# A change to a kernel

A Trainium2 kernel in raw Bass. Each change is traced through the code before it is run; then its result is given, and at the end why.

## The inputs

From the reference program:

~~~python
D_MODEL = 1024
BATCH = 1
SEQ = 512
DEPTH = 1
CHUNK = 64
N_PREV_CHUNKS = 8
BAND_CHUNKS = N_PREV_CHUNKS + 1
N_HEADS = 16
HEAD_DIM = 64
D_ATTN = N_HEADS * HEAD_DIM
D_CONV = D_MODEL
CONV_WIDTH = 3
MAX_REL = 256
D_FF = 4 * D_MODEL
N_BRANCHES = 2
EPS = 1e-6
NEG_INF = -1e30
DEPTH_2 = 2
F32 = jnp.float32
N_MIXERS = 4
GRID_W = 64
MEM_LEN = 256
NORM_EPS = 1e-6
ATT_HEADS = 16
ATT_KV_HEADS = 4
ATT_HEAD_DIM = D_MODEL // ATT_HEADS
ATT_Q_W = ATT_HEADS * ATT_HEAD_DIM
ATT_KV_W = ATT_KV_HEADS * ATT_HEAD_DIM
ROPE_THETA = 10000.0
WINDOW = 128
ATT_BLOCK = 128
NA_ROWS_MAX = 8
NA_COLS = 16
NA_QCOLS = 16
NA_KCOLS = NA_QCOLS + NA_COLS
X_HEADS = 4
X_HEAD_DIM = 128
X_W = X_HEADS * X_HEAD_DIM
HG_KEY_DIM = 128
HG_HEADS = D_MODEL // HG_KEY_DIM
HG_VAL_DIM = D_MODEL // HG_HEADS
HG_W = HG_HEADS * HG_KEY_DIM
HG_CHUNK = 16
SSM_INNER = 2 * D_MODEL
SSM_HEAD_DIM = 64
SSM_HEADS = SSM_INNER // SSM_HEAD_DIM
SSM_GROUPS = 8
SSM_HEADS_PER_GROUP = SSM_HEADS // SSM_GROUPS
def setup_inputs(seed=0):
    out = dict(first_inputs(seed))
    for name, value in second_inputs(seed + 1).items():
        if name != "x":
            out[name + "_2"] = value
    return out
def setup_inputs(seed=0):
    import zlib
    import numpy as np
    out = dict(_drawn_inputs(seed))
    spreads = {}
    factors = {'q_norm_g': 8.0,
     'k_norm_g': 8.0,
     'conv_b': 4.901,
     'b_gate': 8.0,
     'mem_norm_g_2': 4.602,
     'a_sink_2': 8.0,
     'b_lb_logits_2': 60.632,
     'ffn_conv_b_2': 4.283,
     'b_norm_g_2': 8.0}
    for name, (base, spread) in spreads.items():
        noise = np.random.default_rng([zlib.crc32(name.encode()), seed]).standard_normal(out[name].shape)
        drawn = base * np.exp(spread * noise) if base else spread * noise
        out[name] = jnp.asarray(drawn.astype(out[name].dtype))
    for name, factor in factors.items():
        out[name] = (out[name] * factor).astype(out[name].dtype)
    return out
~~~

## The kernel

This version passes the check below. Parts that the changes do not touch are left out, as marked.

~~~python
import itertools
from contextlib import ExitStack
import numpy as np
import concourse.bass as bass
from concourse import mybir
F32 = mybir.dt.float32
F32R = mybir.dt.float32r
ALU = mybir.AluOpType
ACT = mybir.ActivationFunctionType
P = 128
T = 512
D = 1024
# ... lines 13 to 26 left out
MEM = 256
KV_HEADS = 4
X_HEADS = 4
FF2 = 2816 // P
HG_HEADS, HG_CHUNK = 8, 16
CHUNKS = T // HG_CHUNK
BLOCK_CHUNKS = P // HG_CHUNK
TOKENS = ["q0", "q1", "k0", "k1", "v0", "v1"]
# ... lines 35 to 47 left out
for _name, _n in [
    ("norm1_g", 8), ("norm2_g", 8), ("q_g", 1), ("k_g", 1), ("conv_w", 24), ("conv_b", 8), ("b_gate", 16),
    ("norm_g", 64), ("mem_g", 8), ("lb_logits", 32), ("b_norm_g", 8), ("ffn_w", 2 * 3 * FF2), ("ffn_b", 2 * FF2),
# ... lines 51 to 83 left out
def place_accumulators(stages, names):
    last, turn = {}, 0
    for name in names:
        st = stages[name]
        st.banks, st.before = [], []
        for c in range(MEM // P if name.startswith("memv") else st.cbs):
# ... lines 90 to 96 left out
            st.banks.append(bank)
            st.before.append(None if extra else last.get(bank))
# ... lines 99 to 104 left out
    def wait(self):
        if self.last is not None:
            self.eng.wait_ge(*self.last)
    def __call__(self, ins, sem=None):
        sem = self.own if sem is None else sem
# ... lines 110 to 121 left out
class Unit:
    def __init__(self, q, k, width, bias, scale, sink, v, out_part, out_cols, last, dst, bank, blocks, at=0, heads_bias=None):
        self.q, self.k, self.width, self.bias, self.scale, self.sink = q, k, width, bias, scale, sink
# ... lines 125 to 127 left out
def build(nc, stream, x_in, mem_in, consts_in, rope_in, params_in, masks_in, ext_in, out):
# ... lines 129 to 138 left out
    with ExitStack() as ctx:
        def sem(name):
            return ctx.enter_context(nc.semaphore(name))
# ... lines 142 to 170 left out
        ffn_tmp = sb("ffn_tmp", [2, T], at)
# ... lines 172 to 181 left out
        rstd = ar("rstd", [T], 56)
# ... lines 183 to 204 left out
        mem_k = [ar(f"mem_k{i}", [X_HEADS, MEM], 80 + 8 * i) for i in range(2)]
        mem_v = [ar(f"mem_v{i}", [MEM // P, X_HEADS * P], 84 + 8 * i) for i in range(2)]
        o2 = ar("o2", [12, T], 0)
        o_lo2 = ar("o_lo2", [12, T], 0, F32R)
        o_hi2 = ar("o_hi2", [12, T], 24, F32R)
        o_hi3 = Joined(ar("o_hi_x", [X_HEADS - 1, T], 84, F32R), X_HEADS - 1,
                       Joined(ar("o_hi_x3", [1, T], 24, F32R), 1, sb("o_hi_heads", [HG_HEADS, T], 80 * KB, F32R)))
# ... lines 212 to 214 left out
        xq = ar("xq", [X_HEADS, T], 48)
# ... lines 216 to 224 left out
        hg_in = [ar(f"hg_in{i}", [5, T], 24 + 10 * i) for i in range(2)]
# ... lines 226 to 242 left out
        def param(name, i=0):
            c = PARAM_COLS[name]
            return params[:, c + i:c + i + 1]
# ... lines 246 to 248 left out
        ps_o = ctx.enter_context(nc.psum_tensor("ps_o", [P, T], F32))
# ... lines 250 to 267 left out
        banks = [*acc, *ps_s, ps_o, ps_t]
# ... lines 269 to 288 left out
        sq_ready = sem("sq_ready")
# ... lines 290 to 314 left out
        o_taken = sem("o_taken")
        o_copied = sem("o_copied")
        last_made = sem("last_made")
        last_taken = sem("last_taken")
        last_sum = sem("last_sum")
        last_pre = sem("last_pre")
        last_root = sem("last_root")
        last_rstd = sem("last_rstd")
        last_scaled = [sem(f"last_scaled{i}") for i in range(2)]
        last_gained = sem("last_gained")
        gain_made = sem("gain_made")
        gain_taken = sem("gain_taken")
        last_turned = sem("last_turned")
        last_x = sem("last_x")
        eps_made = sem("eps_made")
        o_hi_made = sem("o_hi_made")
        gate_ready = sem("gate_ready")
        conv_ready = sem("conv_ready")
        qk_ready = sem("qk_ready")
        rope_ready = sem("rope_ready")
        gelu_ready = sem("gelu_ready")
        hg_sig = sem("hg_sig")
        hg_key = [sem(f"hg_key{d}") for d in range(2)]
        hg_silu_q = sem("hg_silu_q")
        hg_silu_g = sem("hg_silu_g")
        hg_ln = sem("hg_ln")
        hg_cum = sem("hg_cum")
        hg_exp = sem("hg_exp")
        hg_rest = sem("hg_rest")
        hg_rest_exp = sem("hg_rest_exp")
        hg_k = [sem(f"hg_k{d}") for d in range(2)]
        hg_st = sem("hg_st")
        hg_ket = sem("hg_ket")
        hg_s = sem("hg_s")
        hg_ke = sem("hg_ke")
        hg_u = sem("hg_u")
# ... lines 351 to 357 stand in the diff
        stored = sem("stored")
        units1, units_win, units_x = [], [], [[], []]
        for pair in range(HEADS // 2):
            for t, parity in itertools.product(range(BLOCKS), range(2)):
                h, off = 2 * pair + parity, HEAD_DIM * parity
                cols, last = slice(t * P, (t + 1) * P), parity == 1 and t == BLOCKS - 1
                units1.append(Unit(
                    q=qk[off:off + HEAD_DIM, pair, cols], k=qk[off:off + HEAD_DIM, DT + pair, 0:(t + 1) * P],
                    width=(t + 1) * P, bias=toeplitz[:, parity, T - (t + 1) * P:T], scale=1.0, sink=None,
                    v=[v_tok1[:, b, h * HEAD_DIM:(h + 1) * HEAD_DIM] for b in range(t + 1)],
                    out_part=off, out_cols=(t * P, (t + 1) * P), last=last, dst=o_all[:, pair, :],
                    bank=SCORE_BANKS[2 * (t % 2) + parity], blocks=range(t + 1), heads_bias=(h, t == 0)))
                kv = 2 * (h // 8) + parity
                lo, hi = max(0, t - 1), min(BLOCKS, t + 2)
                m = CONST_COLS["win_mask"] + (lo - t + 1) * P
                units_win.append(Unit(
                    q=q_win[off:off + HEAD_DIM, pair, cols], k=k_win[off:off + HEAD_DIM, kv // 2, lo * P:hi * P],
                    width=(hi - lo) * P, bias=consts[:, m:m + (hi - lo) * P], scale=1.0, sink=(param("sink", h), small["neg_sink"][:, h:h + 1], h),
                    v=[v_win[:, b, kv * HEAD_DIM:(kv + 1) * HEAD_DIM] for b in range(lo, hi)],
                    out_part=off, out_cols=(t * P, (t + 1) * P), last=last, dst=o2[:, pair, :],
                    bank=SCORE_BANKS[2 * (t % 2) + parity], blocks=range(lo, hi)))
        for layer in range(2):
            for h in range(X_HEADS):
                for t in range(BLOCKS):
                    units_x[layer].append(Unit(
                        q=xq[:, h, t * P:(t + 1) * P], k=mem_k[layer][:, h, :], width=MEM, bias=small["zero"][:].to_broadcast([P, MEM]),
                        scale=float(P) ** -0.5, sink=None, v=[mem_v[layer][:, b, h * P:(h + 1) * P] for b in range(MEM // P)],
                        out_part=0, out_cols=(t * P, (t + 1) * P), last=t == BLOCKS - 1,
                        dst=o2[:, h + (0 if layer else DT), :], bank=SCORE_BANKS[t // 2], blocks=range(MEM // P), at=t % 2 * MEM))
        CONV_TILES = stages["conv"].cbs * DT // len(units1)
        conv_turn = lambda c: ((c + 1) * DT - 1) // CONV_TILES + 1
        XQ_FIRST = 13
        X_FIRST = len(units_win)
        SIDE = [("a_in", XQ_FIRST * DT, -2, [3, 3, 2, 2, 1, 2, 1, 1, 1, 2, 1, 1, 1, 1, 1, 1]), ("memk0", 0, 14, [3, 3, 2] * 4),
                ("memv0", 0, 26, [1, 1, 1, 1, 1, 1, 2] * 2), ("memk1", 0, 40, [3, 3, 2] * 4), ("memv1", 0, 52, [1, 1, 2] * 4)]
        side_at, side_end = {}, {}
        for name, i, turn_, counts in SIDE:
            for count in counts:
                for _ in range(count):
                    side_at.setdefault(turn_, []).append((name, i))
# ... lines 398 to 400 left out
        after = lambda turn_: turn_ + (turn_ % TURN != TURN - 1)
# ... lines 402 to 438 left out
                    sp.dma_start(w_raw[:, s, :], stream[bass.ds(it * RING + s, 1)].rearrange("a p n -> p (a n)"))\
                        .then_inc(loaded[s], 16)
            for b in range(BLOCKS):
                for first in (0, DT // 2):
                    cols, tiles = slice(b * P, (b + 1) * P), slice(first, first + DT // 2)
                    sp.wait_ge(last_x, 2 * b + first // (DT // 2) + 1)
                    sp.dma_start(out[:, tiles, cols], x_res[:, tiles, cols]).then_inc(stored, 16)
            sp.wait_ge(stored, 16 * 2 * BLOCKS)
        @block.gpsimd
        def _(pool):
            def split(slot):
                s = slot % RING
                pool.wait_ge(loaded[s], 16 * (slot // RING + 1))
                raw = w_raw[:, s, :]
                hi = w_hi[:, s, :, :].rearrange("p t n -> p (t n)")
                lo = w_lo[:, s, :, :].rearrange("p t n -> p (t n)")
                if slot in ACT_SLOTS:
                    hi_done, first = act_hi, 2 * (slot - ACT_SLOTS[0])
                else:
                    hi_done, first = hi_made, 2 * (slot - len(ACT_SLOTS) * (slot > ACT_SLOTS[0]))
                    for half in (slice(0, D // 2), slice(D // 2, D)):
                        nc.gpsimd.tensor_copy(hi[:, half], raw[:, half]).then_inc(hi_made, 1)
                parts = 2 if slot < 2 else 4
                for i in range(parts):
                    part = slice(i * D // parts, (i + 1) * D // parts)
                    end = i + 1 == parts or 2 * (i + 1) == parts
                    pool.wait_ge(hi_done, first + 1 + 2 * i // parts)
                    nc.gpsimd.tensor_tensor(lo[:, part], raw[:, part], f32(hi[:, part]), ALU.subtract).then_inc(
                        low_quarter if not end else split_made if i + 1 == parts else low_half, 1)
            nc.gpsimd.memset(small["zero"][:], 0.0).then_inc(zero_made, 1)
            pool.wait_ge(zero_made, 1)
            held = {stages["b_out"].first_slot + 6: (hg_chain, HG_HEADS)}
            for name, tiles in {"ffn_in0": 4 * DT, "b_in": 5 * DT, "ffn_in1": 6 * DT}.items():
                held[stages[name].first_slot + 4] = (h_ready, tiles + 2)
            for slot in range(n_slots):
# ... lines 474 to 479 stand in the diff
            t_free = []
            def out_free():
                if n["copied"]:
                    pe.wait_ge(o_copied, n["copied"])
                if n["o"]:
                    pe.wait_ge(o_taken, n["o"])
            def take_t(sem_, value):
                if t_free:
                    pe.wait_ge(*t_free[0])
                t_free[:] = [(sem_, value)]
            def three_passes(st, ps, s, t, x_hi, x_lo, k, cols, done=1):
                hi, lo = w_hi[:, s, t, :], w_lo[:, s, t, :]
                nc.tensor.matmul(ps, hi, x_hi[:, k, 0:cols], start=(k == 0), stop=False)
                nc.tensor.matmul(ps, hi, x_lo[:, k, 0:cols], start=False, stop=False)
                mm = nc.tensor.matmul(ps, lo, x_hi[:, k, 0:cols], start=False, stop=(k == st.kt - 1))
                if t == SLOT_TILES - 1 and done:
                    mm.then_inc(slot_done, done)
            def bank_free(st, c):
                if st.before[c] is not None:
                    before, i = st.before[c]
                    pe.wait_ge(before.free, i + 1)
                elif st.name == "conv":
                    pe.wait_ge(stages["v1"].free, c + 3)
                elif st.name == "gate":
                    pe.wait_ge(s_used, n["unit"])
                elif c == BANKS and st.name not in ("a_out", "b_out"):
                    pe.wait_ge(s_used, n["unit"])
                    out_free()
            def products(st, c, x_hi, x_lo, ready=None):
                bank_free(st, c)
                for k in range(st.kt):
                    tile = c * st.kt + k
                    if tile % SLOT_TILES == 0:
                        pe.wait_ge(split_made, st.first_slot + tile // SLOT_TILES + 1)
                    if ready is not None:
# ... lines 515 to 570 left out
            def sum_square(i, tiles, ones, cols=T, sq=square):
# ... lines 572 to 574 left out
                pe.wait_ge(sq_ready, n["sq"] + 1)
# ... lines 576 to 606 left out
            def attention(units, p, p_t, also, begun=False):
# ... lines 608 to 625 left out
                def weigh(turn_):
# ... lines 627 to 636 left out
                    for at, (lane, b, i) in enumerate(order):
# ... lines 638 to 640 left out
                        mm = nc.tensor.matmul(
                            ps_o[g[0].out_part:g[0].out_part + rows, g[first].out_cols[0]:g[end - 1].out_cols[1]].rearrange("p (u n) -> p u n", n=P),
# ... lines 643 to 721 left out
            for _ in range(WARM):
                nc.tensor.matmul(ps_o[:, 0:P], small["zero"][:].to_broadcast([P, P]), small["zero"][:].to_broadcast([P, P]), start=True, stop=True)
# ... lines 724 to 752 left out
            def gain_rows(then, half):
                lead_block = GAIN_LEADS[half]
                bank_free(then, lead_block)
                for i in range(DT // 2):
                    mm = nc.tensor.matmul(banks[then.banks[lead_block]][:, i * P:(i + 1) * P],
                                          param("norm_g", 56 + half * DT // 2 + i).to_broadcast([P, P]), const("ident"), start=True, stop=True)
                mm.then_inc(gain_made, 1)
            def last_block(st, x_hi, x_lo, sq, then):
# ... lines 761 to 778 left out
                for b in range(BLOCKS):
                    mm = nc.tensor.matmul(ps_o[:, b * P:(b + 1) * P], rstd[:, b:b + 1].to_broadcast([P, P]), const("ident"),
# ... lines 781 to 831 left out
            def conv_mlp(layer):
# ... lines 833 to 850 left out
                last_block(st, hid_hi, hid_lo, ffn_tmp, stages["b_in"])
# ... lines 852 to 901 left out
            for turn_, steps in side_at.items():
                for name, i in steps:
                    also[turn_].append(lambda name=name, i=i: side_step(name, i))
# ... lines 905 to 908 left out
            also[X_FIRST - 1].append(mem_ready)
# ... lines 910 to 915 left out
            for k, turn_ in enumerate(A_OUT_TURNS):
                also[X_FIRST + turn_].append(lambda k=k: out_lead(k))
# ... lines 918 to 931 left out
            def head_in(h, j):
                if h < HG_HEADS:
                    first = (X_HEADS + 5 * h) * DT
# ... lines 935 to 940 left out
                else:
                    for k in [(0, 1), (2, 3), (4, 5), (6, 7, 8), ()][j]:
                        out_lead(k)
                        if k == 4:
                            head_sum(HG_HEADS - 2)
# ... lines 946 to 960 left out
            first = X_HEADS * DT
# ... lines 962 to 965 left out
            pe.wait_ge(st.free, X_HEADS + 2)
# ... lines 967 to 997 left out
                else:
                    pe.wait_ge(hg_s, 5 * h + 2)
                    level(2, ps_s[1])
                    pe.wait_ge(hg_s, 5 * h + 3)
                    own(1, ps_s[0])
            def head_keys(h, d):
                take_t(hg_ke, 2 * h + d + 1)
                for b in range(BLOCKS):
                    mm = nc.tensor.transpose(ps_t[:, b * P:(b + 1) * P], hg_block_k[d][:, b * P:(b + 1) * P], const("ident"))
                mm.then_inc(hg_ket, 1)
            def head_updates(h, d):
                bank = ps_s[1 - d]
                pe.wait_ge(v_ready, v0 + h + 1)
                pe.wait_ge(hg_s, 5 * h + 4 + d)
                pe.wait_ge(hg_ke, 2 * h + d + 1)
                for b in range(BLOCKS - 1):
                    src = b + d
                    mm = nc.tensor.matmul(bank[:, b * P:(b + 1) * P], [hg_ke_f, hg_ke_b][d][:, src, :], hg_v[:, src, :],
                                          start=True, stop=True)
                mm.then_inc(hg_u, 1)
            def head_sum(h):
                take_t(hg_log, h + 1)
                pe.wait_ge(sq_ready, n["sq"] + 1)
                nc.tensor.matmul(ps_t[:], const("ones"), ffn_tmp[:, 0, :], start=True, stop=True).then_inc(sq_used, 1)
                n["sq"] += 1
            def head_out(h):
                pe.wait_ge(hg_chain, h + 1)
                out_free()
                for b in range(BLOCKS):
                    cols = slice(b * P, (b + 1) * P)
                    parts = [(hg_v[:, b, :], hg_ke_f[:, b, :])]
                    if b:
                        parts.append((hg_state_f[:, b - 1, :], hg_qb_f[:, cols]))
                    if b < BLOCKS - 1:
                        parts.append((hg_state_b[:, b, :], hg_qb_b[:, cols]))
                    for i, (left, right) in enumerate(parts):
# ... lines 1034 to 1039 stand in the diff
                if h:
                    head_updates(h - 1, 0)
                    head_updates(h - 1, 1)
                head_in(h + 1, 1)
                if h:
                    head_out(h - 1)
                transpose_v(st, X_HEADS + 5 * h + 1, hg_in[h % 2][:, 1, :])
                head_in(h + 1, 2)
                if h == 0:
                    head_in(1, 3)
                head_scores(h, 0)
                head_keys(h, 0)
                if h:
                    head_in(h + 1, 3)
                else:
                    head_in(1, 4)
                head_scores(h, 1)
                head_keys(h, 1)
                if h:
                    head_in(h + 1, 4)
                head_scores(h, 2)
            st = stages["b_out"]
            lead_tiles, early = BANKS * st.kt, st.kt - 1
            out_lead(9)
            head_updates(HG_HEADS - 1, 0)
            head_updates(HG_HEADS - 1, 1)
            out_lead(10)
            head_out(HG_HEADS - 1)
            block_tiles(st, lead_tiles, lead_tiles + 3, o_hi3, o_lo2)
            head_sum(HG_HEADS - 1)
            block_tiles(st, lead_tiles + 3, lead_tiles + early, o_hi3, o_lo2, done=0)
            out_last_lead(11, 1 + early // SLOT_TILES)
            block_tiles(st, lead_tiles + early, lead_tiles + st.kt, o_hi3, o_lo2)
            mixer_out(st, o_hi3, stages["ffn_in1"], BANKS + 1)
            conv_mlp(1)
        squared_heads = []
        @block.scalar
        def _(act):
            n = {"sq": 0, "y": 0, "rms": 0, "unit": 0, "rstd": 0, "x": 0, "next": 0}
            def squared(src, cols=T, sq=square):
# ... lines 1080 to 1082 left out
                nc.scalar.activation(sq[:, n["sq"] % bufs, 0:cols], src, ACT.Square).then_inc(sq_ready, 1)
                n["sq"] += 1
            def post_norm(st, sq=square):
# ... lines 1086 to 1099 left out
                root(n["y"], 1.0 / D, small["eps_d"][:], BLOCKS, summed=y_sum)
            def root(sums, scale, eps, cols=T, dst=rms, summed=sq_used):
# ... lines 1102 to 1104 left out
                nc.scalar.activation(dst[:, 0:cols], ps_t[:, 0:cols], ACT.Sqrt, scale=scale, bias=eps).then_inc(rms_ready, 1)
                n["rms"] += 1
            def x_half(i, gain, dst=None):
                nc.scalar.activation(h_hi[:, i, :] if dst is None else dst, x_res[:, i, :], ACT.Copy, scale=gain(i)).then_inc(x_hi_made, 1)
# ... lines 1109 to 1115 left out
            def x_root():
                root(n["x"] // DT, 1.0 / D, small["eps_d"][:], summed=x_summed)
            def attention(units, p, p_t, also, between=None):
                u0 = n["unit"]
                def exps(i):
# ... lines 1121 to 1125 left out
                    nc.scalar.activation(part, part, ACT.Exp, scale=-1.0,
# ... lines 1127 to 1158 left out
                def out_of(j):
                    if units[2 * j + 1].last:
                        act.wait_ge(pv_done, u0 + 2 * j + 2)
                        nc.scalar.activation(units[2 * j + 1].dst, ps_o[:], ACT.Copy).then_inc(o_copied, 1)
# ... lines 1163 to 1179 left out
            for part, (first, end) in enumerate(zip(X_CUTS[:-1], X_CUTS[1:])):
# ... lines 1181 to 1183 left out
                for i in range(first, end):
                    nc.scalar.activation(h_hi[:, i, :], x_res[:, i, :], ACT.Copy, scale=param("norm1_g", i)).then_inc(x_hi_made, 1)
# ... lines 1186 to 1188 left out
            nc.scalar.activation(small["eps_tok"][:], small["rms_tok"][:], ACT.Square, scale=(HEAD_DIM * EPS) ** 0.5).then_inc(eps_made, 1)
# ... lines 1190 to 1200 left out
            def take_tokens(i):
                g, b = divmod(i, BLOCKS)
                act.wait_ge(qk_turned, i + 1)
                nc.scalar.activation(qk[:, BANKS * g:BANKS * (g + 1), b * P:(b + 1) * P], ps_t[:].rearrange("p (c n) -> p c n", n=P),
                                     ACT.Copy, scale=param("q_g") if g < 2 else small["k_g8"][:]).then_inc(qk_ready, 1)
            def take_values(g):
                for b in range(BLOCKS):
                    act.wait_ge(*token_made(BLOCKS * g + b))
                    nc.scalar.activation(v_tok1[:, b, T * (g - 4):T * (g - 3)], token_bank[BLOCKS * g + b][:], ACT.Copy,
                                         scale=small["rstd_tok"][:, b:b + 1]).then_inc(stages[TOKENS[g]].free, 1)
# ... lines 1211 to 1221 left out
            nc.scalar.activation(small["lb_exp"][:], small["lb_exp"][:], ACT.Exp).then_inc(setup_act, 1)
            attention(units1, probs, probs_t, {}, lambda: take_values(5))
            for c in range(2 * DT):
                act.wait_ge(stages["gate"].free, c + 1)
                nc.scalar.activation(gates[:, c, :], gates[:, c, :], ACT.Tanh, scale=0.5,
                                     bias=small["half_gate_b"][:, c:c + 1]).then_inc(gate_ready, 1)
            st, gain = stages["out"], lambda i: param("norm2_g", i)
# ... lines 1229 to 1247 left out
            def gelus(layer):
                for i in range(FF2):
                    act.wait_ge(conv_ready, layer * FF2 + i + 1)
                    t_ = ffn_tmp[:, i % 2, :]
# ... lines 1252 to 1257 left out
            def next_input(gain, summed=True, after_first=None):
# ... lines 1259 to 1271 left out
                else:
                    root(n["sq"], 1.0 / D, small["eps_d"][:])
            for i in range(DT):
                act.wait_ge(stages["down1"].free, i + 1)
                x_half(i, lambda i: param("norm_g", i))
# ... lines 1277 to 1282 left out
            root(n["x"] // DT, 1.0 / D, small["eps_d"][:], MEM + 2, summed=x_summed)
            quarter, st = HEAD_DIM // 2, stages["a_in"]
            for i in range(10):
# ... lines 1286 to 1289 left out
                for a in range(0, P, quarter):
                    b = a + quarter if a % HEAD_DIM == 0 else a - quarter
                    nc.scalar.activation(ps_s[i % 2][a:a + quarter, :], banks[st.banks[i]][b:b + quarter, :], ACT.Copy,
                                         scale=-size if b > a else size).then_inc(rope_half, 1)
            def mem_halves(tiles):
                for i in tiles:
                    nc.scalar.activation(mem_hi[:, i, :], mem[:, i, :], ACT.Copy, scale=param("mem_g", i)).then_inc(x_hi_made, 1)
            def take_memory(layer):
                st_ = stages[f"memv{layer}"]
                act.wait_ge(slot_done, st_.first_slot + st_.slots)
                for b in range(MEM // P):
                    nc.scalar.activation(mem_v[layer][:, b, :], banks[st_.banks[b]][:], ACT.Copy,
                                         scale=small["rstd_mem"][:, MEM + b:MEM + b + 1]).then_inc(st_.free, 1)
            also = {2 * i: lambda i=i: mem_halves([i]) for i in range(DT)}
            for layer in range(2):
                also[after(side_done(f"memv{layer}", 0))] = lambda layer=layer: take_memory(layer)
            attention(units_win + units_x[0], probs2, probs2_t, also)
            post_norm(stages["a_out"])
            next_input(lambda i: param("norm_g", 16 + i))
            gelus(0)
            post_norm(stages["ffn_out0"], sq=ffn_tmp)
            next_input(lambda i: param("norm_g", 32 + i))
            st = stages["b_in"]
            v0 = 2
            def head_act(h, j, func, done):
                if 0 <= h < HG_HEADS:
                    act.wait_ge(st.free, X_HEADS + 5 * h + j + 1)
                    t_ = hg_in[h % 2][:, j, :]
                    nc.scalar.activation(t_, t_, func).then_inc(done, 1)
            def head_gates(h):
                head_act(h, 0, ACT.Silu, hg_silu_q)
                head_act(h - 1, 4, ACT.Silu, hg_silu_g)
            def head_sigmoids(h):
                for j in (2, 3):
                    head_act(h, j, ACT.Sigmoid, hg_sig)
            def head_logs(h):
                for d in range(2):
                    i = 8 * d + h
                    f_ = hg_in[h % 2][:, 2 + d, :]
                    act.wait_ge(hg_key[d], h + 1)
                    nc.scalar.activation(f_, f_, ACT.Ln, scale=small["one_less"][:, i:i + 1],
                                         bias=small["lower"][:, i:i + 1]).then_inc(hg_ln, 1)
            def head_square(h):
                act.wait_ge(hg_o, h + 1)
                squared(ps_o[:], sq=ffn_tmp[:, 0:1, :])
# ... lines 1335 to 1350 stand in the diff
                    act.wait_ge(hg_u, 2 * h - 1 + d)
                nc.scalar.activation([hg_ke_f, hg_ke_b][d][:].rearrange("p b n -> p (b n)"), ps_t[:], ACT.Copy).then_inc(hg_ke, 1)
            def head_forget(h):
                if h == HG_HEADS:
                    return
                for d, key in enumerate([hg_key_f, hg_key_b]):
                    i = 8 * d + h
                    act.wait_ge(hg_sig, 2 * h + d + 1)
                    if h:
                        act.wait_ge(hg_k[d], h)
                    nc.scalar.activation(key[:], hg_in[h % 2][:, 2 + d, :], ACT.Identity, scale=small["less_one"][:, i:i + 1],
                                         bias=small["one_less"][:, i:i + 1]).then_inc(hg_key[d], 1)
            def head_rest(h, d):
                act.wait_ge(hg_rest, 2 * h + d + 1)
                end, near, rest = (end_f, end_b)[d][:, 1:CHUNKS + 1], (near_f, near_b)[d][:], hg_in[h % 2][:, 2 + d, :]
                nc.scalar.activation(small["decay_" + "fb"[d]][:], end, ACT.Exp)
                nc.scalar.activation(near, near, ACT.Exp)
                nc.scalar.activation(rest, rest, ACT.Exp).then_inc(hg_rest_exp, 1)
            def round_slot(h, at):
                slot = ACT_SLOTS[0] + 5 * h + at
                if slot in ACT_SLOTS:
                    s = slot % RING
                    act.wait_ge(loaded[s], 16 * (slot // RING + 1))
                    hi = w_hi[:, s, :, :].rearrange("p t n -> p (t n)")
                    for half in (slice(0, D // 2), slice(D // 2, D)):
                        nc.scalar.activation(hi[:, half], w_raw[:, s, half], ACT.Copy).then_inc(act_hi, 1)
# ... lines 1377 to 1383 stand in the diff
                                                     len(units_x[1]) - 2: lambda: head_logs(0)})
            head_gates(0)
            for h in range(HG_HEADS):
                if h:
                    head_logs(h)
                    head_keys(h - 1, 1)
                round_slot(h, 0)
                for d, (qd, grow) in enumerate([(hg_qd_f, hg_grow_f), (hg_qd_b, hg_grow_b)]):
                    act.wait_ge(hg_cum, 2 * h + d + 1)
                    b_ = hg_in[h % 2][:, 2 + d, :]
                    nc.scalar.activation(qd[:], b_, ACT.Exp).then_inc(hg_exp, 1)
                    nc.scalar.activation(grow[:], b_, ACT.Exp, scale=-1.0).then_inc(hg_exp, 1)
                round_slot(h, 1)
                if h == HG_HEADS - 1:
                    heads_hi(0, 2)
                head_rest(h, 0)
                round_slot(h, 2)
                if h == 0:
                    head_rest(h, 1)
                elif h == HG_HEADS - 1:
                    heads_hi(2, 6)
                if h:
                    head_square(h - 1)
                act.wait_ge(vt_done, v0 + h + 1)
                nc.scalar.activation(hg_v[:].rearrange("p b n -> p (b n)"), ps_t[:], ACT.Copy).then_inc(v_ready, 1)
                if 0 < h < HG_HEADS - 1:
                    head_rest(h, 1)
                if h:
                    head_root()
                if h == HG_HEADS - 1:
                    head_rest(h, 1)
                round_slot(h, 3)
                head_keys(h, 0)
                head_gates(h + 1)
                round_slot(h, 4)
                if h < HG_HEADS - 1:
                    head_sigmoids(h + 1)
                    head_forget(h + 1)
            head_keys(HG_HEADS - 1, 1)
            head_square(HG_HEADS - 1)
# ... lines 1424 to 1426 left out
            next_input(lambda i: param("norm_g", 48 + i), after_first=lambda: take_gain(1))
            gelus(1)
            def last_square(half, b):
# ... lines 1430 to 1432 left out
                nc.scalar.activation(ffn_tmp[:, b % 2, :], bank, ACT.Square, accum_out=last_sums[:, BLOCKS * half + b:BLOCKS * half + b + 1]).then_inc(last_sum, 1)
# ... lines 1434 to 1442 left out
            for b in range(BLOCKS):
# ... lines 1444 to 1446 left out
                nc.scalar.activation(last_rms[:, b:b + 1], last_sums[:, BLOCKS + b:BLOCKS + b + 1], ACT.Sqrt, scale=1.0 / D,
# ... lines 1448 to 1452 left out
                nc.scalar.activation(last_o[:, b % 2, 0, :], last_y[:, b, :], ACT.Copy, scale=last_inv[:, b:b + 1]).then_inc(last_scaled[0], 1)
        @block.vector
        def _(dve):
# ... lines 1456 to 1497 left out
            def add_norm(gain, next_gain=None, summed=True):
# ... lines 1499 to 1502 left out
                step(nc.vector.reciprocal(rstd[:, 0:BLOCKS], rms[:, 0:BLOCKS]), rms_used)
                dve.wait_ge(y_rstd, n["y"])
                def scaled_y(i):
                    step.wait()
                    step(nc.vector.scalar_tensor_tensor(ps_s[i % 2][:], y_all[:, i, :], gain(i), ps_o[:], ALU.mult, ALU.mult),
                         o_taken if i == DT - 1 else None)
# ... lines 1509 to 1553 left out
            def attention(units, p, also):
                u0 = n["unit"]
                def top(i):
# ... lines 1557 to 1564 left out
                    step(nc.vector.tensor_tensor_reduce(p[:, b, u.first:u.first + u.width], banks[u.bank][:, u.at:u.at + u.width], u.bias, -u.scale,
# ... lines 1566 to 1607 left out
            for part, (first, end) in enumerate(zip(X_CUTS[:-1], X_CUTS[1:])):
                dve.wait_ge(x_loaded[part], 16)
                for i in range(first, end):
                    dve.wait_ge(x_hi_made, i + 1)
                    step.wait()
                    step(nc.vector.scalar_tensor_tensor(h_lo[:, i, :], x_res[:, i, :], param("norm1_g", i), f32(h_hi[:, i, :]),
# ... lines 1614 to 1616 left out
            step(nc.vector.tensor_scalar(small["k_g8"][:], param("k_g"), float(HEAD_DIM) ** 0.5, None, ALU.mult))
# ... lines 1618 to 1694 left out
            def conv(c):
                i, part = divmod(c, 3)
                t_, u = ffn_tmp[:, 0, :], ffn_tmp[:, 1, :]
                scaled(conv_st, c, t_ if part == 0 else u)
                step.wait()
                if part == 1:
                    w = [param("conv_w", 8 * k + i) for k in range(3)]
                    step(nc.vector.tensor_tensor(u, u, t_, ALU.mult))
                    step.wait()
                    step(nc.vector.tensor_scalar(t_, u, w[2], param("conv_b", i), ALU.mult, ALU.add))
# ... lines 1705 to 1711 left out
            for c in range(conv_st.cbs):
                also[conv_turn(c)].append(lambda c=c: conv(c))
# ... lines 1714 to 1734 left out
            st, gain = stages["out"], lambda i: param("norm2_g", i)
# ... lines 1736 to 1753 left out
            for half in range(2):
# ... lines 1755 to 1763 left out
                for i in range(DT):
# ... lines 1765 to 1767 left out
                    if half == 1:
                        x_rest(i, lambda i: param("norm_g", i))
                        x_sum(i)
            def conv_mlp(layer, next_gain, summed=True):
                invert_rms(rstd_in)
                st = stages[f"ffn_in{layer}"]
                def conv(i):
                    g, t_ = hid_tmp[:, i, :], ffn_tmp[:, i % 2, :]
                    w = [param("ffn_w", (3 * layer + k) * FF2 + i) for k in range(3)]
                    scaled(st, 2 * i, g)
                    step.wait()
                    step(nc.vector.tensor_scalar(t_, g, w[1], param("ffn_b", layer * FF2 + i), ALU.mult, ALU.add))
# ... lines 1780 to 1784 left out
                def hidden(i):
                    up, t_ = hid_tmp[:, i, :], ffn_tmp[:, i % 2, :]
# ... lines 1787 to 1790 left out
                def hidden_rest(i):
                    dve.wait_ge(hid_hi_made, layer * FF2 + i + 1)
                    step.wait()
                    step(nc.vector.tensor_tensor(hid_lo[:, i, :], ffn_tmp[:, i % 2, :], f32(hid_hi[:, i, :]), ALU.subtract), hid_ready)
# ... lines 1795 to 1800 left out
                if layer == 0:
                    take_y(stages["ffn_out0"], ffn_tmp)
                    add_norm(lambda i: param("norm_g", 24 + i), next_gain, summed)
# ... lines 1804 to 1831 left out
            def mixer_out(layer):
                take_y(stages["ab"[layer] + "_out"], square)
                add_norm(lambda i: param("norm_g", 32 * layer + 8 + i), lambda i: param("norm_g", 32 * layer + 16 + i))
            def split_out(i, o_hi, taken=None):
                if taken is not None:
                    dve.wait_ge(o_copied, taken)
                split(o2[:, i, :], o_hi[:, i, 0:T], o_lo2[:, i, :], o_ready)
# ... lines 1839 to 1869 left out
            def mem_rest(i):
# ... lines 1871 to 1873 left out
                step(nc.vector.scalar_tensor_tensor(mem_lo[:, i, :], mem[:, i, :], param("mem_g", i), f32(mem_hi[:, i, :]),
                                                    ALU.mult, ALU.subtract), h_ready)
            also = {i: [] for i in range(len(units_win) + len(units_x[0]))}
            also[0].append(lambda: dve.wait_ge(mem_loaded, 16))
            for i in range(DT):
                also[2 * i + 1].append(lambda i=i: mem_rest(i))
            for c in range(XQ_FIRST, st.cbs):
                also[after(side_done("a_in", c))].append(lambda c=c: scaled(st, c, xq[:, c - 12, :]))
            for layer in range(2):
                for c in range(BANKS):
                    also[after(side_done(f"memk{layer}", c))].append(
                        lambda layer=layer, c=c: scaled(stages[f"memk{layer}"], c, mem_k[layer][:, c, :], rstd_of=small["rstd_mem"]))
            first_o = n["o"]
            for i, turn_ in enumerate(O_SPLIT_TURNS):
                also[X_FIRST + turn_].append(lambda i=i: split_out(i, o_hi2, first_o + i + 1))
            attention(units_win + units_x[0], probs2, also)
            split_out(DT + X_HEADS - 1, o_hi2, n["o"])
            mixer_out(0)
            conv_mlp(0, lambda i: param("norm_g", 32 + i))
            invert_rms(rstd_in)
            st = stages["b_in"]
            for j in range(X_HEADS):
                scaled(st, j, xq[:, j, :])
            def head_in(h, j):
                if h < HG_HEADS:
                    scaled(st, X_HEADS + 5 * h + j, hg_in[h % 2][:, j, :])
# ... lines 1900 to 1906 left out
            def heads_rest(first, end):
                for i in range(first, end):
                    dve.wait_ge(o_hi_made, i + 1)
                    step.wait()
                    step(nc.vector.tensor_tensor(o_lo2[:, X_HEADS + i, :], o2[:, X_HEADS + i, :], f32(o_hi3[:, X_HEADS + i, 0:T]),
# ... lines 1912 to 1928 left out
            def head_sums(h):
                for d in range(2):
                    b_ = hg_in[h % 2][:, 2 + d, :]
# ... lines 1932 to 1936 left out
            def head_decays(h, d):
                b_, end, near = hg_in[h % 2][:, 2 + d, :], (end_f, end_b)[d], (near_f, near_b)[d]
# ... lines 1939 to 1955 left out
            def head_queries(h, d):
# ... lines 1957 to 1959 left out
                step(nc.vector.tensor_tensor(qd[d][:], qd[d][:], hg_in[h % 2][:, 0, :], ALU.mult))
# ... lines 1961 to 1972 left out
                        [P, CHUNKS // m // 2, m, HG_CHUNK])
                step.wait()
                step(nc.vector.tensor_tensor(dst, src, by, ALU.mult), done)
            def head_levels(h, d):
                rest = hg_in[h % 2][:, 2 + d, :]
                dve.wait_ge(hg_rest_exp, 2 * h + d + 1)
                step.wait()
                step(nc.vector.tensor_tensor(rest, rest, key[d][:], ALU.mult))
                own_half = lambda ap: ap.rearrange("p (s x t) -> p s x t", x=2, t=HG_CHUNK)[:, :, d, :]
                step.wait()
                step(nc.vector.tensor_copy(own_half(hg_level_k[:, 0, :]), own_half(rest)))
                for level in range(2):
                    decayed(hg_level_q[:, level, :], qd[d][:], d, 0, level, 1 - d)
                    decayed(hg_level_k[:, level + 1, :], rest, d, 1, level, d)
                decayed(hg_block_k[d][:], rest, d, 1, 2, None, hg_k[d])
            def head_blocks(h):
                if h:
                    dve.wait_ge(hg_o, h)
                for d in range(2):
                    decayed(qb[d][:], qd[d][:], d, 0, 2, None)
                    before, decay, blk = near_of(d, 0, 2), small_of("decay", d), small_of("block", d)
                    at_ = slice(0 if d else BLOCK_CHUNKS - 1, None, BLOCK_CHUNKS)
                    step.wait()
                    step(nc.vector.tensor_tensor(blk[:], before[:, at_], decay[:, at_], ALU.mult))
            def head_scores(h, part):
                def keep(name, into, bank):
                    nth = ["f0", "1", "2", "3", "b0"].index(name)
                    mask = masks[:, KEEP_COLS[name]:KEEP_COLS[name] + P].unsqueeze(1).to_broadcast([P, BLOCKS, P])
                    dve.wait_ge(hg_st, 5 * h + nth + 1)
                    step.wait()
                    step(nc.vector.copy_predicated(into[:], mask, bank[:].rearrange("p (b n) -> p b n", n=P)), hg_s)
                if part == 0:
                    keep("f0", hg_s_f, ps_s[0])
                elif part == 1:
                    keep("1", hg_s_f, ps_s[1])
                    keep("2", hg_s_f, ps_s[0])
# ... lines 2009 to 2029 stand in the diff
                step.wait()
                step(nc.vector.tensor_tensor(ps_o[:], o, ps_o[:], ALU.mult), o_taken)
                step.wait()
                step(nc.vector.tensor_tensor(o_lo2[:, k, :], ps_o[:], f32(hi), ALU.subtract), o_ready)
            attention(units_x[1], probs2, {2: [lambda: head_in(0, 2)], 8: [lambda: head_in(0, 3)], 14: [lambda: head_sums(0)],
                                           len(units_x[1]) - 1: [lambda: head_in(0, 4)]})
            dve.wait_ge(pv_done, n["unit"])
            for t_ in [end_f, end_b]:
                step.wait()
                step(nc.vector.memset(t_[:], 0.0))
            x_o = n["o"]
            for h in range(HG_HEADS):
                if h:
                    head_sums(h)
                head_decays(h, 0)
                if h:
                    head_states(h - 1)
                else:
                    for s_ in (hg_s_f, hg_s_b):
                        step.wait()
                        step(nc.vector.memset(s_[:], 0.0))
                head_in(h + 1, 0)
                if h == HG_HEADS - 1:
                    heads_rest(0, 2)
                head_queries(h, 0)
                head_levels(h, 0)
                if h == HG_HEADS - 1:
                    heads_rest(2, 6)
# ... lines 2058 to 2065 stand in the diff
                if 0 < h < HG_HEADS - 1:
                    head_out(h - 1)
                if h == HG_HEADS - 2:
                    split_out(X_HEADS - 1, o_hi3, x_o)
                head_in(h + 1, 3)
                head_scores(h, 1)
                if h == 0:
                    head_blocks(h)
                if h == HG_HEADS - 1:
                    head_out(h - 1)
                head_in(h + 1, 4)
                head_scores(h, 2)
                if h == HG_HEADS - 1:
                    split_out(X_HEADS + h - 1, o_hi3)
                if 1 <= h < X_HEADS:
                    split_out(h - 1, o_hi3, x_o)
            head_states(HG_HEADS - 1)
            last_head_out()
            mixer_out(1)
            conv_mlp(1, None)
            last_blocks()
def weight_tiles(w):
    k, n = w.shape
    return w.reshape(k // P, P, n // P, P).transpose(2, 0, 1, 3).reshape(-1, P, P)
def columns(a):
    return np.ascontiguousarray(a.reshape(-1, P).T)
def span_mask(i, half, d):
    queries = i[i // half % 2 == (1 if d == "f" else 0)]
    keys_in = i // half % 2 == (0 if d == "f" else 1)
    return keys_in[:, None] & (i[:, None] // half // 2 == queries[None, :] // half // 2)
def shape_constants():
    i = np.arange(P)
    q, k = i[:, None], i[None, :]
    rot = np.zeros((P, P), np.float32)
    half = HEAD_DIM // 2
    for m in range(P):
# ... lines 2102 to 2120 left out
def layout(a):
# ... lines 2122 to 2134 left out
    b_in = [b_in[40 + i] for i in range(X_HEADS)] + [b_in[8 * part + h] for h in range(HG_HEADS) for part in range(5)]
# ... lines 2136 to 2171 left out
~~~

## The check

Each version is built for the chip and then run in the instruction-level simulator with its race detector on. The run must end, and the outputs must be finite and agree with the reference within bounds. A version can fail by a data race, a semaphore race, a deadlock, NaN or inf, wrong values, a read of memory that it has not written, or a refusal by the build. The simulator fills memory that was never written with NaN and refuses most reads of bytes that still belong to an earlier tile.

## Change 1, to the kernel above

~~~diff
--- before.py
+++ after.py
@@ -351,7 +351,6 @@
         hg_chain = sem("hg_chain")
         hg_log = sem("hg_log")
         hg_rstd = sem("hg_rstd")
-        hg_normed = sem("hg_normed")
         hg_gated = sem("hg_gated")
         hg_last_hi = sem("hg_last_hi")
         hg_o = sem("hg_o")
@@ -474,6 +473,7 @@
                 if slot in held:
                     pool.wait_ge(*held[slot])
                 split(slot)
+        taken_heads = []
         @block.tensor
         def _(pe):
             n = {"sq": 0, "y": 0, "rms": 0, "v": 0, "unit": 0, "o": 0, "copied": 0, "h": 0, "x": 0}
@@ -1034,6 +1034,7 @@
                         mm = nc.tensor.matmul(ps_o[:, cols], left, right, start=(i == 0), stop=(i == len(parts) - 1))
                 mm.then_inc(hg_o, 1)
                 n["o"] += 1
+                taken_heads.append(n["o"])
             v0 = n["v"]
             for h in range(HG_HEADS):
                 head_in(h + 1, 0)
@@ -1335,16 +1336,11 @@
                 squared_heads.append(n["sq"])
             def head_root():
                 act.wait_ge(sq_used, n["sq"])
-                if n["rstd"]:
-                    act.wait_ge(hg_normed, n["rstd"])
                 nc.scalar.activation(ffn_tmp[:, 1, :], ps_t[:], ACT.Ln, scale=1.0 / P, bias=small["eps_v"][:]).then_inc(hg_log, 1)
                 n["rstd"] += 1
                 act.wait_ge(hg_log, n["rstd"])
-                root = ffn_tmp[:, 1, :]
-                if n["rstd"] == HG_HEADS:
-                    act.wait_ge(hg_gated, 1)
-                    root = ps_o[:]
-                nc.scalar.activation(root, ffn_tmp[:, 1, :], ACT.Exp, scale=-0.5).then_inc(hg_rstd, 1)
+                act.wait_ge(hg_gated, n["rstd"])
+                nc.scalar.activation(ps_o[:], ffn_tmp[:, 1, :], ACT.Exp, scale=-0.5).then_inc(hg_rstd, 1)
             def head_keys(h, d):
                 act.wait_ge(hg_ket, 2 * h + d + 1)
                 if h:
@@ -1377,7 +1373,7 @@
             def heads_hi(first, end):
                 act.wait_ge(slot_done, st.first_slot + st.slots)
                 for i in range(first, end):
-                    act.wait_ge(hg_normed, i + 1)
+                    act.wait_ge(o_taken, taken_heads[i])
                     nc.scalar.activation(o_hi3[:, X_HEADS + i, 0:T], o2[:, X_HEADS + i, :], ACT.Copy).then_inc(o_hi_made, 1)
             act.wait_ge(forget_made, 1)
             attention(units_x[1], probs2, probs2_t, {len(units_x[1]) - 5: lambda: head_sigmoids(0), len(units_x[1]) - 4: lambda: head_forget(0),
@@ -2009,21 +2005,20 @@
                 else:
                     keep("3", hg_s_f, ps_s[1])
                     keep("b0", hg_s_b, ps_s[0])
+            def head_gated(h):
+                dve.wait_ge(hg_silu_g, h + 1)
+                dve.wait_ge(sq_ready, squared_heads[h])
+                step.wait()
+                step(nc.vector.scalar_tensor_tensor(o2[:, X_HEADS + h, :], ps_o[:], param("b_norm_g", h), hg_in[h % 2][:, 4, :], ALU.mult, ALU.mult),
+                     hg_gated)
             def head_out(h):
                 dve.wait_ge(hg_rstd, h + 1)
                 step.wait()
-                step(nc.vector.scalar_tensor_tensor(o2[:, X_HEADS + h, :], ps_o[:], param("b_norm_g", h), ffn_tmp[:, 1, :], ALU.mult, ALU.mult),
-                     o_taken)
-                dve.wait_ge(hg_silu_g, h + 1)
-                step.wait()
-                step(nc.vector.tensor_tensor(o2[:, X_HEADS + h, :], o2[:, X_HEADS + h, :], hg_in[h % 2][:, 4, :], ALU.mult), hg_normed)
+                step(nc.vector.tensor_tensor(o2[:, X_HEADS + h, :], o2[:, X_HEADS + h, :], ps_o[:], ALU.mult), o_taken)
             def last_head_out():
                 h, k = HG_HEADS - 1, X_HEADS + HG_HEADS - 1
                 o, hi = o2[:, k, :], o_hi3[:, k, 0:T]
-                dve.wait_ge(hg_silu_g, h + 1)
-                dve.wait_ge(sq_ready, squared_heads[h])
-                step.wait()
-                step(nc.vector.scalar_tensor_tensor(o, ps_o[:], param("b_norm_g", h), hg_in[h % 2][:, 4, :], ALU.mult, ALU.mult), hg_gated)
+                head_gated(h)
                 dve.wait_ge(hg_rstd, h + 1)
                 step.wait()
                 step(nc.vector.tensor_tensor(hi, o, ps_o[:], ALU.mult), hg_last_hi)
@@ -2058,8 +2053,12 @@
                 head_decays(h, 1)
                 head_in(h + 1, 1)
                 head_queries(h, 1)
+                if h == HG_HEADS - 1:
+                    head_gated(h - 1)
                 head_levels(h, 1)
                 head_scores(h, 0)
+                if 0 < h < HG_HEADS - 1:
+                    head_gated(h - 1)
                 head_in(h + 1, 2)
                 if h:
                     head_blocks(h)
~~~

### Trace

1. The hunks, in order.
 - `hg_normed` is deleted.
 - `taken_heads = []` is added ahead of the tensor block.
 - PE `head_out` appends `n["o"]` to it.
 - ACT `head_root` drops the `hg_normed` wait, always waits `hg_gated >= n["rstd"]`, and always writes the Exp to `ps_o`.
 - `heads_hi` waits `o_taken >= taken_heads[i]`.
 - DVE gains `head_gated` (reads `ps_o`, the gain and `hg_in[..][:, 4, :]`, writes `o2[:, 4+h, :]`, increments `hg_gated`). `head_out` becomes one multiply of `o2` by `ps_o` carrying `o_taken`.
 - `last_head_out` calls `head_gated(7)`.
 - The head loop calls `head_gated(h - 1)` after `head_scores(h, 0)` for h = 1..6, and before `head_levels(h, 1)` for h = 7.

2. Are both lists filled when read? `taken_heads` is appended in the tensor body and read in the scalar body, which is later in the text. `squared_heads` runs from the scalar body to the vector body in the same way. `head_out` on PE is called for heads 0..6 in the loop and for head 7 after it, so the list has 8 entries. `heads_hi(0, 2)` and `heads_hi(2, 6)` read indices 0..5. The index is in range.

3. Does `taken_heads[i]` name the right `o_taken` value? PE's `out_free` waits `o_taken` at `n["o"]` before refilling `ps_o`, so `n["o"]` counts expected `o_taken` increments. After head i's append, the value counts that head's own consumption. DVE `head_out(i)` gives exactly one `o_taken`, now on the final product, and `last_head_out` gives one for head 7. The increment therefore marks the finished `o2` row. Only DVE lines are shown incrementing it, so no second source confuses the wait.

4. Who touches `ps_o` for one head? Take head 0, consumed in trip h = 1.
 - PE `head_out(0)` ends with `hg_o` = 1.
 - ACT `head_square(0)` waits `hg_o >= 1`, reads `ps_o` and increments `sq_ready`.
 - DVE `head_gated(0)` waits `sq_ready >= squared_heads[0]`, so the ACT read is over.
 - `head_root` waits `hg_gated >= 1` before Exp writes `ps_o`.
 - DVE `head_out(0)` waits `hg_rstd >= 1`, reads `ps_o` and gives `o_taken`.
 - PE `head_out(1)` passes `out_free` only after that.
 The Trainium skill's PSUM page says that two engines on one bank and quadrant collide even when both read; here each pair is separated by a completed semaphore.

5. With the `hg_normed` wait removed, can Ln of head i+1 overwrite `ffn_tmp[:, 1, :]` while it is still used? DVE no longer reads that row for the heads. Its only reader is Exp of head i on ACT. That Exp increments `hg_rstd`, DVE waits on it and gives `o_taken`, PE waits on that in `out_free` and gives `hg_o`, and ACT `head_square(i+1)` waits on `hg_o` before the next Ln. The chain orders the overwrite by semaphores. The first Ln had no such wait before either, because `n["rstd"]` was 0. Ln to Exp still goes through `hg_log`.

6. Is there a cycle in the middle trips, h = 1..6? ACT now stalls in `head_root` until DVE runs `head_gated(h-1)`. DVE before that point needs `head_levels(h, 1)`, hence `hg_rest_exp >= 2h + 2`. ACT issues `head_rest(h, 1)` before `head_root` under `if 0 < h < HG_HEADS - 1`. For h = 1 that gives 4, which is enough. DVE also needs `head_scores(h, 0)`, hence `hg_st >= 5h + 1` from PE. PE issues `head_out(h-1)`, `transpose_v`, `head_in(h+1, 2)`, `head_scores(h, 0)`, and only then `head_keys(h, 0)`. ACT's `head_keys(h, 0)` and `head_gates(h+1)` come after `head_root`, but PE's score step precedes the key transposes that `head_keys(h, 0)` serves.

7. Could PE be held before that score step by ACT work queued after the root? `transpose_v` needs `ps_t` free and its copy to `hg_v` is before `head_root`. In trip 7 `head_sum(6)` lies in `head_in(8, 2)`; its place in other trips is in left-out lines. It must precede or not block `head_keys(h, 0)`, since `take_t` chains `ps_t` users through `hg_log`, which Ln gives without waiting on `hg_gated`. The slot for `head_in(h+1, 2)` might depend on ACT rounding; the `ACT_SLOTS` list is left out, so its lead cannot be counted. No printed line closes a cycle.

8. The last trip, h = 7, differs: ACT runs `head_rest(7, 1)` after `head_root`. If DVE waited in `head_levels(7, 1)` first, the engines would wait on each other. The diff places `head_gated(6)` before `head_levels(7, 1)`. What `head_gated(6)` needs is `hg_silu_g >= 7`, from `head_gates(7)` in trip 6, and `head_square(6)`. The latter comes after `heads_hi(2, 6)`, which needs `o_taken` through head 5; DVE's `head_out(5)` was in trip 6. PE's `head_out(6)` needs `hg_chain >= 7` from `head_states(6)`, early in trip 7. DVE's `heads_rest(2, 6)` also precedes `head_decays(7, 1)`, so the leading `out_lead` products have their inputs. Then `head_root` sees `hg_gated` = 7 and ACT goes on.

9. For head 7 `last_head_out` calls `head_gated(7)`, making `hg_gated` 8. The last `head_root`, after `head_square(7)` (its call is in left-out lines), waits for 8 where it formerly waited for 1. Heads 0..6 supply 7 and this call supplies the eighth, so the count agrees.

10. Are the `hg_in[..][:, 4, :]` and `o2` rows safe? In trip h, `head_gated(h-1)` reads buffer (h-1)%2, and the next DVE write to that row is `head_in(h+1, 4)`, later on the same queue, in a trip that has a `head_out` and its `step.wait()` between. `o2[:, 4+h-1, :]` is written by `head_gated`, then read by `head_out` after `step.wait()`; ACT's `heads_hi` reads it only after `o_taken`. `split_out` for head 6 follows `head_out(6)`. Layer-1 attention writes rows 0..3 only.

11. Are the operands legal and the values right? Each DVE instruction has one PSUM tensor, `ps_o`, with an SBUF partner. The skill's PSUM page allows one PSUM tensor input and fp32 writes by ScalarE. The result is o · gain · silu · rstd, only reassociated, so rounding alone changes.

12. Weighing: the riskiest new access is ACT's Exp writing `ps_o` over the head's output, closed by `act.wait_ge(hg_gated, n["rstd"])` on one side and `dve.wait_ge(hg_rstd, h + 1)` on the other. The residual doubt is a hang through left-out PE or slot lines. The forecast is a pass.

Verdict before the run: it passes the check (chance of passing: 85 in 100).

### Result

The version passed the check. It also gave the right result on a Trainium2 chip.

## Why change 1 passed

A near version deadlocked:

~~~text
DeadlockException: Deadlock detected!
simulate(): machine quiescent with 50 timeline(s) still parked — deadlock:
  core 0 I-14397: parked on SemWait { wait: SyncWait { sync_type: semaphore, id: 230, ant_name: Some("hg_k1"), wait_mode: sem_ge_imm, wait_value: Some(8), wait_reg: None }, receive_overhead_ns: 29 }
  core 0 I-18398: parked on SemWait { wait: SyncWait { sync_type: semaphore, id: 239, ant_name: Some("hg_gated"), wait_mode: sem_ge_imm, wait_value: Some(7), wait_reg: None }, receive_overhead_ns: 8 }
[cut]
~~~

From that version to this one:

~~~diff
--- before.py
+++ after.py
@@ -2054,7 +2054,9 @@
                 head_in(h + 1, 1)
                 head_queries(h, 1)
+                if h == HG_HEADS - 1:
+                    head_gated(h - 1)
                 head_levels(h, 1)
                 head_scores(h, 0)
-                if h:
+                if 0 < h < HG_HEADS - 1:
                     head_gated(h - 1)
                 head_in(h + 1, 2)
~~~

The weak place is trip h = 7. There ACT issues `head_root()` before `head_rest(h, 1)`, while for 0 < h < 7 it issues `head_rest(h, 1)` first. `head_root` now waits `act.wait_ge(hg_gated, n["rstd"])`, which is 7 in that trip. DVE's `head_levels(7, 1)` waits `hg_rest_exp` at 2·7 + 1 + 1 = 16, and that increment comes from `head_rest(7, 1)`, queued behind the root on ACT.

The line that keeps it right is `if h == HG_HEADS - 1:` with `head_gated(h - 1)` ahead of `head_levels(h, 1)`: DVE gives the seventh `hg_gated` before it needs ACT's rest.

The near version called `head_gated(h - 1)` only after `head_levels` and `head_scores(h, 0)`, for every h above 0. Its message shows a wait on `hg_gated` for 7, which matches `head_root`, and one on `hg_k1` for 8, which only `head_levels(7, 1)` can supply. DVE's own wait, likely `hg_rest_exp` at 16, is not in the uncut part.

The rule comes from the code: each queue's waits are met in program order, so two engines must not each queue the other's increment behind their own wait. For `ps_o` itself, the semaphore chain from `hg_o` to `o_taken` separates the accesses.

The trace in hindsight. The forecast was right. Step 8 decided it: it saw that ACT runs `head_rest(7, 1)` after `head_root` and that DVE waiting in `head_levels(7, 1)` first would lock both, which is the near version's deadlock. Step 7 rested on left-out PE and `ACT_SLOTS` lines, and step 9 on the left-out `head_root` call for head 7. The pass, in the simulator and on the chip, settles the doubt in step 12 about a hang there. Step 12 named the Exp write into `ps_o` as the riskiest access, while the near run shows the issue order in trip 7 to be at least as fragile.

To carry over. When a change adds a wait from one engine to another inside a loop whose last trip issues its steps in a different order, walk that trip on both queues and check that the two engines do not each queue the other's awaited increment behind their own wait.
